# A change to a kernel

A Trainium2 kernel in Tile. Each change is traced through the code before it is run; then its result is given, and at the end why.

## The inputs

From the reference program:

~~~python
D_MODEL = 1024
BATCH = 1
SEQ = 256
DEPTH = 2
EPS = 1e-6
GLA_HEADS = 4
GLA_DK = 128
GLA_DV = 256
GLA_GATE_RANK = 16
GLA_GATE_TAU = 16.0
GLA_CHUNK = 64
GLA_PROJ = GLA_HEADS * (2 * GLA_DK + 2 * GLA_DV) + GLA_GATE_RANK
SWA_HEADS = 16
SWA_KV_HEADS = 4
SWA_GROUP = SWA_HEADS // SWA_KV_HEADS
SWA_HEAD_DIM = 64
SWA_WINDOW = 128
SWA_BLOCK = 128
ROT_DIM = SWA_HEAD_DIM // 4
ROPE_THETA = 500000.0
PEER_HEADS = 8
PEER_N_KEYS = 128
PEER_EXPERTS = PEER_N_KEYS * PEER_N_KEYS
PEER_TOPK = 16
PEER_QDIM = 256
PEER_BLOCK = 128
CHUNK = 64
Q_BLOCK = 128
D_FF = 4 * D_MODEL
A_HEADS = 4
A_DQK = 128
A_DV = D_MODEL // A_HEADS
B_HEADS = 8
B_NOPE = 128
B_ROPE = 64
B_VDIM = D_MODEL // B_HEADS
B_QLORA = 384
B_KVLORA = 256
ROPE_THETA_2 = 10000.0
N_A = DEPTH // 2
N_B = DEPTH - N_A
A_PROJ = A_HEADS * (2 * A_DQK + A_DV) + D_MODEL + 2 * A_HEADS
_drawn_inputs = setup_inputs
def setup_inputs(seed=0):
    out = dict(first_inputs(seed))
    for name, value in second_inputs(seed + 1).items():
        if name != "x":
            out[name + "_2"] = value
    return out
def setup_inputs(seed=0):
    import zlib
    import numpy as np
    out = dict(_drawn_inputs(seed))
    spreads = {}
    factors = {'norm_g': 3.314,
     'gla_b_g2': 4.359,
     'gla_norm_g': 7.062,
     'kv_mod_b': 6.407,
     'kv_norm_g': 8.0,
     'swa_sinks': 8.0,
     'mod_b_2': 2.682,
     'norm_g_2': 3.094,
     'a_head_norm_2': 8.0,
     'b_q_norm_2': 8.0,
     'kv_mod_b_2': 8.0,
     'kv_norm_2': 8.0,
     'kv_lora_norm_2': 8.0}
    for name, (base, spread) in spreads.items():
        noise = np.random.default_rng([zlib.crc32(name.encode()), seed]).standard_normal(out[name].shape)
        drawn = base * np.exp(spread * noise) if base else spread * noise
        out[name] = __import__('jax').numpy.asarray(drawn.astype(out[name].dtype))
    for name, factor in factors.items():
        out[name] = (out[name] * factor).astype(out[name].dtype)
    return out
~~~

## The kernel

This version passes the check below. Parts that the changes do not touch are left out, as marked.

~~~python
from collections import deque
from contextlib import ExitStack
import numpy as np
import concourse.bass as bass
import concourse.tile as tile
from concourse import act_sets, mybir
from concourse._compat import with_exitstack
F32 = mybir.dt.float32
F32R = mybir.dt.float32r
I32 = mybir.dt.int32
U32 = mybir.dt.uint32
AF = mybir.ActivationFunctionType
ALU = mybir.AluOpType
X = mybir.AxisListType.X
PSUM = bass.MemoryType.PSUM
TABLES = {n: i for i, n in enumerate(act_sets.set_names())}
T = 256
D = 1024
KD = D // 128
# ... lines 20 to 42 left out
def _constants():
# ... lines 44 to 48 left out
    def rot(head, half):
# ... lines 50 to 55 left out
    out["rot1"] = rot(64, 8)
    out["rot2"] = rot(64, 32)
# ... lines 58 to 71 left out
    out["sel"] = sel.reshape(128, 512)
# ... lines 73 to 85 left out
def _om(w):
    k, n = w.shape
    w = w.reshape(k // 128, 128, n // 128, 128)
    return [w[:, :, j].transpose(1, 0, 2).reshape(128, k) for j in range(n // 128)]
def _kom(w):
    k, n = w.shape
    b = w.reshape(k // 128, 128, n // 128, 128).transpose(1, 0, 2, 3).reshape(128, -1)
    return [b[:, i:i + 1024] for i in range(0, b.shape[1], 1024)]
def _km(w):
    return [w[k:k + 128] for k in range(0, w.shape[0], 128)]
def _pad(w, n):
    return np.concatenate([w, np.zeros((w.shape[0], n - w.shape[1]), w.dtype)], 1)
def _weight_chunks(a):
    c = []
    def zipped(*lists):
        return [x for group in zip(*lists) for x in group]
    w = a["gla_w_in"][0]
    c += zipped(_km(w[:, 2048:3072]), _km(w[:, 1024:2048]))
    c += _om(_pad(w[:, 3072:3088], 128))
# ... lines 105 to 111 stand in the diff
        r += [v[:, j] for j in range(128)]
# ... lines 113 to 138 stand in the diff
    c += _km(w[:, 1024:2048])
    c += _om(np.repeat(w[:, 3072:3080], 32, axis=1))
    c += zipped(_om(w[:, 512:1024]), _om(w[:, :512]))
    og = w[:, 2048:3072].reshape(4, 2, 128, 2, 512).transpose(3, 0, 2, 1, 4)
    c += [og[e, i].reshape(128, 1024) for e in range(2) for i in range(4)]
    c += _km(a["a_w_out_2"][0])
    c += ffn(0)
    wd = a["w_dkv_2"]
    c += _kom(np.concatenate([wd, wd[:, 256:320]], 1))
    c += _kom(a["b_w_qa_2"][0])
    wu = a["w_ukv_2"].reshape(256, 8, 256)
    kn = _om(wu[:, :, :128].reshape(256, 1024))
    c += [np.concatenate(kn[4 * i:4 * i + 4], 1) for i in range(2)]
    c += _km(wu[:, :, 128:].reshape(256, 1024))
    wb = a["b_w_qb_2"][0].reshape(384, 8, 192)
    for j in range(4):
        rope = np.concatenate([wb[:, 2 * j, 128:], wb[:, 2 * j + 1, 128:]], 1)
        c.append(np.concatenate(_om(rope) + _om(wb[:, 2 * j, :128]), 1))
        c += _om(wb[:, 2 * j + 1, :128])
# ... lines 158 to 173 left out
def _mods(base, parts):
    for q in parts:
        MOD_ORDER.extend(range(base + 8 * q, base + 8 * q + 8))
# ... lines 177 to 184 left out
def _mod_tiles(a):
    def rows(w):
        return w.T.reshape(-1, 128, D)
# ... lines 188 to 196 left out
def _columns(a):
    def col(v):
        return np.asarray(v).reshape(-1, 128).T
# ... lines 200 to 214 left out
class Stream:
    RAW, HI, LO = 3, 3, 3
    def __init__(self, k, dram):
        self.k, self.nc, self.dram = k, k.nc, dram
        self.off = [0]
        for w in WIDTHS:
            self.off.append(self.off[-1] + 128 * w)
# ... lines 222 to 231 left out
    def high(self, upto):
        while self.nh < min(upto, len(WIDTHS)):
            i, w = self.nh, WIDTHS[self.nh]
            t = self.k.wpool.tile([128, 1024], F32R, name="whi", bufs=self.HI)
            self.nc.scalar.copy(t[:, :w], self.raw[i][:, :w])
            self.hi[i] = t
            self.nh += 1
    def low(self, upto):
        while self.nl < min(upto, len(WIDTHS)):
            i, w = self.nl, WIDTHS[self.nl]
            t = self.k.wpool.tile([128, 1024], F32R, name="wlo", bufs=self.LO)
            self.nc.vector.tensor_sub(t[:, :w], self.raw.pop(i)[:, :w], self.hi[i][:, :w].bitcast(F32))
            self.lo[i] = t
            self.nl += 1
    def prepare(self, ahead=0):
        i = self.at + ahead
        self.high(i + self.HI)
        self.low(i + self.LO)
        self.load(i + self.LO + self.RAW)
    def next(self, budget=1400, prepare=True):
        i = self.at
        if prepare:
            self.prepare()
            self.k.pump(budget)
        self.at += 1
        return self.hi.pop(i), self.lo.pop(i)
class Region:
    def __init__(self, ap):
        self.ap, self.at, self.tags = ap, 0, {}
    def tile(self, shape, dtype, name=None, tag=None, bufs=1):
        n = int(np.prod(shape[1:]))
        key = tag or name
        if key not in self.tags:
            self.tags[key] = ([self.cut(n) for _ in range(bufs)], [0])
# ... lines 266 to 271 stand in the diff
        self.at += n
        return t
class Stats:
    def __init__(self, k, pool, dim, n, name=None):
        self.k, self.pool, self.dim, self.n, self.name = k, pool, dim, n, name
        self.seen, self.squares, self.ready, self.first = 0, deque(), deque(), True
        self.ss = k.pw([128, T])
    def add(self, src):
        q = self.pool.tile([128, T], F32, name="sq", tag="sq", bufs=6)
        self.k.nc.scalar.activation(q, src, AF.Square)
        self.squares.append((self.seen, q))
        self.seen += 1
    def pairs(self, lag=0):
        while self.squares and self.squares[0][0] + lag < self.seen:
# ... lines 286 to 294 left out
            self.ready.append((i, q))
    def sums(self):
        while self.ready:
            i, q = self.ready.popleft()
            self.k.nc.tensor.matmul(self.ss, self.k.ones, q, start=self.first, stop=i == self.n - 1,
                                    skip_group_check=True)
            self.first = False
    def close(self):
# ... lines 303 to 306 left out
        r = k.keep.tile([128, T], F32, name="r", tag="r") if self.name is None else \
            self.pool.tile([128, T], F32, name=self.name, tag=self.name)
        nc.scalar.activation(r, self.ss, AF.Ln, scale=1.0 / self.dim, bias=k.eps)
        nc.scalar.activation(r, r, AF.Exp, scale=-0.5)
        return r
class Kernel:
    def __init__(self, ctx, tc, ins, out, dump=None, stop=None):
# ... lines 314 to 317 left out
        self.live = []
# ... lines 319 to 339 left out
        for _ in self.mod_gen or ():
# ... lines 341 to 350 left out
    def col(self, name, i=0, n=1):
        o = COLS[name][0] + i
        return self.cols[:, o:o + n]
# ... lines 354 to 358 left out
    def pw(self, shape):
        return self.psum.tile(shape, F32, name="w", tag="w", bufs=4)
    def pacc(self):
        return [self.psum.tile([128, 512], F32, name="acc", tag="acc", bufs=4) for _ in range(4)]
# ... lines 363 to 371 left out
    def linear(self, out, x, chunk, n=KD, at=0):
        wh, wl = chunk
# ... lines 374 to 376 left out
    def linears(self, outs, x, each=lambda: None):
        n = len(outs)
        for c in range(n):
            wh, wl = self.w.next()
            for i in range(8):
                k, j = divmod(8 * c + i, n)
                s = slice(i * 128, (i + 1) * 128)
                self.mm3(outs[j], (wh[:, s], wl[:, s]), (x[0][:, k], x[1][:, k]), k == 0, k == KD - 1)
            each()
    def accumulate(self, acc, chunk, x, first, last, each=lambda d: None):
        wh, wl = chunk
# ... lines 388 to 393 left out
    def tokens(self, acc, x, chunk, k, first, last):
        wh, wl = chunk
# ... lines 396 to 402 left out
    def mods(self, lo, hi, pool, bufs, ahead=2, each=False, c=None):
# ... lines 404 to 414 left out
        if c is not None and not each:
            self.act_c()
        for i in range(lo, hi):
# ... lines 418 to 420 left out
            self.nc.vector.scalar_tensor_tensor(t, t, 1.0, self.cact, op0=ALU.mult, op1=ALU.mult,
                                                accum_out=self.modc[:, n:n + 1])
            if each:
                self.nc.vector.tensor_add(self.modc[:, n:n + 1], self.modc[:, n:n + 1], self.col("modb", n))
            elif n % 8 == 7:
                self.nc.vector.tensor_add(self.modc[:, n - 7:n + 1], self.modc[:, n - 7:n + 1],
                                          self.col("modb", n - 7, 8))
# ... lines 428 to 441 left out
    def rstd(self, pool, srcs, dim, name, between):
        st = Stats(self, pool, dim, len(srcs), name)
        for s in srcs:
            st.add(s)
        between()
        return st.close()
    def x_stats(self, pool, update=lambda d: None):
        st = Stats(self, pool, D, KD)
        for d in range(KD):
            update(d)
            st.add(self.x[:, d])
            if d % 2:
                st.pairs(2)
        self.r = st.close()
    def gain(self, pool, sc, g, name):
        a = pool.tile([128, 8], F32, name=name, tag=name)
        self.nc.vector.scalar_tensor_tensor(a, self.modc[:, sc:sc + 8], 1.0, g, op0=ALU.add,
                                            op1=ALU.mult)
        return a
    def pair(self, pool, n, name, bufs=1):
        return (pool.tile([128, n, T], F32R, name=name + "h", tag=name + "h", bufs=bufs),
# ... lines 463 to 475 stand in the diff
        t = pool.tile([128, T], F32, name="nt", tag="nt", bufs=3)
        nc.vector.scalar_tensor_tensor(t, s, a, r, op0=ALU.mult, op1=ALU.mult)
        if b is None:
            nc.scalar.copy(h[0][:, d], t)
        else:
            nc.scalar.activation(h[0][:, d], t, AF.Identity, bias=b)
        if between is not None:
            between()
        def low():
            hi = h[0][:, d].bitcast(F32)
            if b is None:
                nc.vector.tensor_sub(h[1][:, d], t, hi)
            else:
                nc.vector.scalar_tensor_tensor(h[1][:, d], t, b, hi, op0=ALU.add, op1=ALU.subtract)
        return low
    def xs(self):
        return [self.x[:, d] for d in range(KD)]
    def split(self, pool, src, shape, name, bufs=2):
        h = pool.tile(shape, F32R, name=name + "h", tag=name + "h", bufs=bufs)
        l = pool.tile(shape, F32R, name=name + "l", tag=name + "l", bufs=bufs)
        self.nc.scalar.copy(h, src)
        self.nc.vector.tensor_sub(l, src, h.bitcast(F32))
        return h, l
    def evacuate(self, acc, dst):
        for i, (a, d) in enumerate(zip(acc, dst)):
            (self.nc.vector.tensor_copy if i % 2 else self.nc.scalar.copy)(d, a)
    def add_gated(self, pool, acc, x, g, first=False):
        chunk = self.w.next(prepare=False)
        st = Stats(self, pool, D, KD)
        def each(d):
            self.nc.vector.scalar_tensor_tensor(self.x[:, d], self.part(acc, d), self.modc[:, g + d:g + d + 1],
                                                self.x[:, d], op0=ALU.mult, op1=ALU.add)
            st.add(self.x[:, d])
            if d % 2:
                st.pairs(2)
        self.accumulate(acc, chunk, x, first, True, each)
        self.r = st.close()
    def add_sandwich(self, pool, acc, x, g, gn, last=False):
        nc = self.nc
        gg = pool.tile([128, 8], F32, name="gg", tag="gg")
        nc.vector.tensor_mul(gg, self.modc[:, g:g + 8], gn)
        chunk = self.w.next(prepare=False)
        st = Stats(self, pool, D, KD, "ry")
        def each(d):
            st.add(self.part(acc, d))
            if d % 2:
                st.pairs(2)
        self.accumulate(acc, chunk, x, False, True, each)
        ry = st.close()
# ... lines 525 to 543 left out
        nc.vector.tensor_scalar(a, a, self.col(inv), None, op0=ALU.mult)
# ... lines 545 to 560 left out
        nc.scalar.activation(c, a, AF.Sin, scale=0.5)
# ... lines 562 to 566 left out
    def rotate(self, pool, ps, rot, cos, sin, outs, scale=1.0):
        nc = self.nc
        xs = pool.tile([128, T], F32, name="rx", tag="rx", bufs=3)
        nc.scalar.copy(xs, ps)
        yield
        p = self.pw([128, T])
        nc.tensor.matmul(p, rot, xs, start=True, stop=True)
        t = pool.tile([128, T], F32, name="rt", tag="rt", bufs=2)
        nc.vector.tensor_mul(t, p, sin)
        nc.vector.tensor_mul(xs, xs, cos)
        for part, dst in outs:
            nc.vector.tensor_add(dst[part], xs[part], t[part])
        yield
    def run(self):
        nc, tc, ctx = self.nc, self.tc, self.ctx
        self.wpool = ctx.enter_context(tc.tile_pool(name="wpool", bufs=1))
        self.keep = ctx.enter_context(tc.tile_pool(name="keep", bufs=1))
        self.psum = ctx.enter_context(tc.tile_pool(name="psum", bufs=1, space=PSUM))
# ... lines 585 to 591 left out
        self.modc = self.keep.tile([128, 224], F32, name="modc")
# ... lines 593 to 609 left out
    def step(self):
        for g in list(self.live):
            try:
                next(g)
            except StopIteration:
                self.live.remove(g)
    def head_norm(self, P, o, scale, ss):
        junk = P.tile([128, 256], F32, name="junk", tag="junk", bufs=2)
        self.nc.scalar.activation(junk, o, AF.Square, scale=scale, accum_out=ss)
    def head_rstd(self, rr, ss):
        nc = self.nc
        nc.scalar.activation(rr, ss, AF.Ln, scale=1.0 / 256, bias=self.eps)
        nc.scalar.activation(rr, rr, AF.Exp, scale=-0.5)
# ... lines 623 to 654 left out
    def gla(self):
        with self.tc.tile_pool(name="gla", bufs=1, reuse_waits="tile") as P:
            self._gla(P)
    def _gla(self, P):
# ... lines 659 to 663 left out
        for _ in range(3):
# ... lines 665 to 668 left out
        og, acc = [self.pw([128, 512]) for _ in range(4)], self.pacc()
        ga = P.tile([128, 8], F32, name="ga")
        for k in range(KD):
# ... lines 672 to 679 left out
            low = self.normed_tile(P, self.x[:, k], self.r, ga[:, k:k + 1], self.modc[:, k:k + 1], h, k,
# ... lines 681 to 795 left out
        acc = self.pacc()
        starts = {1: [gates(0)], 2: [gates(1)], 6: [head(0)], 7: [head(1)], 8: [head(2)], 9: [head(3)]}
        for n in range(19):
            if n == 7:
                self.mod_rate = 1.75
            if n < 9:
                p = self.pw([128, T])
                self.linear(p, h, w.next())
                if n == 0:
                    nc.scalar.copy(gl, p)
                elif n % 2:
                    nc.scalar.copy(ks[:, n // 2], p)
                else:
                    nc.scalar.activation(qs[:, n // 2 - 1], p, AF.Copy, scale=128.0 ** -0.5)
            elif n < 12:
                self.pump(0)
            else:
                i = n - 12
                self.accumulate(acc, w.next(), (oT[0][:, i], oT[1][:, i]), i == 0, False)
            self.live += starts.get(n, [])
            self.step()
        self.finish_mods()
        self.add_gated(P, acc, (oT[0][:, 7], oT[1][:, 7]), 16)
    def peer(self, l):
        nc, tc, w = self.nc, self.tc, self.w
        base = 48 * l
        with tc.tile_pool(name=f"peer{l}", bufs=1, reuse_waits="tile") as Q:
            AG = Q.tile([128, 128, T], F32, name="AG")
            with tc.tile_pool(name=f"peeru{l}", bufs=1, reuse_waits="tile") as P:
                self._peer_u(P, AG, l, base)
            if l == 0:
                self.late = self.later.enter_context(tc.tile_pool(name="rope1", bufs=1, side="right"))
            with tc.tile_pool(name=f"peerv{l}", bufs=1, reuse_waits="tile") as P:
# ... lines 829 to 831 left out
                for j in range(127):
                    if j == 16 and l == 0:
                        self.rotary = [self.late.tile([128, T], F32, name=n) for n in ("cos", "sin")]
                        scratch = [AG[:, i] for i in range(3)]
                        scratch[0] = scratch[0].bitcast(I32)
                        self.bg.append(self.rope("inv1", *self.rotary, scratch))
                    if j == 2:
                        self.start_mods(mods, 0.62 if l == 0 else 0.5)
                    while ahead < min(128, j + 2):
                        wp[ahead] = self.split(P, AG[:, ahead], [128, T], "W", 3)
                        ahead += 1
                    self.accumulate(acc, w.next(), wp.pop(j), j == 0, False)
                self.finish_mods()
                self.tables("natural_log_exp_and_others")
# ... lines 846 to 855 stand in the diff
        t4 = lambda n, name, dt=F32: Z.tile([128, n], dt, name)
        bhsk = lambda t: t.rearrange("p (b h s k) -> p b h s k", b=2, h=8, s=2)
        sk = t4(256, "sk").rearrange("p (s n) -> p s n", s=2)
        nc.sync.dma_start(sk, self.ins["subkeys"][l])
        V, I, If = bhsk(t4(512, "V")), bhsk(t4(512, "I", U32)), bhsk(t4(512, "If"))
        C = t4(256, "C").rearrange("p (b h k) -> p b h k", b=2, h=8)
        CI = t4(256, "CI", U32).rearrange("p (b h k) -> p b h k", b=2, h=8)
        CJ = t4(64, "CJ", U32).rearrange("p (s b k) -> p s b k", s=2, b=2)
# ... lines 864 to 867 left out
        sm = t4(32, "sm").rearrange("p (n b h) -> p n b h", n=2, b=2)
        gT = P.tile([128, 2, T], F32, name="gT")
        iT = P.tile([128, 2, T], F32, name="iT")
        iota16 = self.iota[:, None, 0:16].to_broadcast([128, 16, 16])
        wide = [128, 16, 16]
        def best(items):
            n = (len(items) and items[0][2].shape[-1]) + 70
# ... lines 875 to 886 left out
        def topk_head(hd):
            yield from best([(V[:, b, hd, s], I[:, b, hd, s], S[:, b, hd, s])
                             for b in range(2) for s in range(2)])
            for b in range(2):
                nc.vector.tensor_tensor(cand[:, b].rearrange("p (a k) -> p a k", a=16),
                                        V[:, b, hd, 0, :, None].to_broadcast(wide),
                                        V[:, b, hd, 1, None, :].to_broadcast(wide), op=ALU.add)
# ... lines 894 to 901 left out
            for n, (s, b) in enumerate(each):
                nc.vector.tensor_tensor(eq[:, n], PA[:, s, b, :, None].to_broadcast(wide), iota16,
                                        op=ALU.is_equal)
            yield 1350
            for n, (s, b) in enumerate(each):
# ... lines 907 to 912 left out
        def topk_end():
# ... lines 914 to 927 left out
            for b in range(2):
# ... lines 929 to 933 left out
                nc.scalar.copy(gT[:, 0, t], p[:, 0])
                nc.scalar.activation(gT[:, 1, t], p[:, 0], AF.Copy, scale=-1.0)
                nc.scalar.copy(iT[:, 0:2, t], p[:, 1:3])
# ... lines 937 to 939 left out
        def place():
            iota4 = self.iota[:, None, :].to_broadcast([128, 4, 128])
            made = {}
            for n in range(T // 4 + 2):
                if n >= 2:
                    m, d = n - 2, done["tiles"]
                    dst = AG[:, :, 4 * m:4 * m + 4].rearrange("p i t -> p t i")
# ... lines 947 to 954 left out
                if n < T // 4:
                    o1 = P.tile([128, 4, 128], F32, name="o1", tag="o1", bufs=2)
                    o2 = P.tile([128, 4, 128], F32, name="o2", tag="o2", bufs=2)
                    s = slice(4 * n, 4 * n + 4)
                    nc.vector.tensor_tensor(o1, iota4, iT[:, 0, s, None].to_broadcast([128, 4, 128]),
                                            op=ALU.is_equal)
                    t = 4 * n + 3
                    nc.vector.tensor_scalar(o2[:, 3], self.iota, iT[:, 1, t:t + 1], gT[:, 0, t:t + 1],
                                            op0=ALU.is_equal, op1=ALU.mult)
                    for u in range(3):
                        t = 4 * n + u
                        nc.scalar.activation(o2[:, u], self.iota, AF.Abs, scale=-1.0,
                                             bias=iT[:, 1, t:t + 1])
                    for u in range(3):
                        t = 4 * n + u
                        nc.scalar.activation(o2[:, u], o2[:, u], AF.Relu, scale=gT[:, 1, t:t + 1],
                                             bias=gT[:, 0, t:t + 1])
                    made[n] = (o1, o2)
                yield 1e9
        def query(i, p):
            q = Z.tile([128, T], F32, "q", bufs=3)
            nc.scalar.copy(q, p)
            yield
            ps = self.pw([128, 2, 128])
            for b in range(2):
                nc.tensor.matmul(ps[:, b], q[:, b * 128:(b + 1) * 128], sk[:, i % 2], start=True, stop=True)
            nc.scalar.copy(S[:, :, i // 2, i % 2], ps)
            if i % 2:
                self.bg.append(topk_head(i // 2))
                if i == 15:
# ... lines 985 to 997 stand in the diff
            self.step()
        def evac(j, p):
            n = done["tokens"]
            if n < T:
                nc.scalar.activation(AG[:, j, n:], p[:, n:], AF.Gelu)
            if n:
                ge = P.tile([128, T], F32, name="ge", tag="ge", bufs=2)
                nc.scalar.activation(ge[:, :n], p[:, :n], AF.Gelu)
                nc.vector.tensor_mul(AG[:, j, :n], AG[:, j, :n], ge[:, :n])
            done["tiles"] = j + 1
        prev = None
        for j in range(128):
            if j == 90:
                self.finish(TK)
            if TK not in self.bg and not self.live and PL is not None:
                if next(PL, None) is None:
                    PL = None
            ch = w.next()
            p = self.pw([128, T])
            self.linear(p, h, ch)
            self.step()
            if prev is not None:
# ... lines 1020 to 1022 left out
        for _ in PL or ():
            pass
    def swa(self):
        with self.tc.tile_pool(name="swa", bufs=1, reuse_waits="tile") as P:
            self._swa(P)
        self.later.close()
    def _swa(self, P):
        nc, w = self.nc, self.w
        rot = self.const("rot1", P)
        mask = self.const("swa", P)
        kz = P.tile([128, 4, T], F32, name="kz")
        nc.gpsimd.memset(kz, 0.0)
        vz = P.tile([128, 4, 2, 128], F32, name="vz")
# ... lines 1036 to 1071 stand in the diff
                ps = self.pw([128, 384])
                nc.tensor.matmul(ps[:, 0:128], q[:, 0:128], kz[:, kv + e, 0:128], start=True, stop=True)
                nc.tensor.matmul(ps[:, 128:384], q[:, 128:256], kz[:, kv + e], start=True, stop=True)
                nc.vector.scalar_tensor_tensor(sm[:, e], ps, 0.125, mask, op0=ALU.mult, op1=ALU.add)
            yield from self.softmax(P, sm, st, [self.col("sinks", hd) for hd in heads])
            pT = yield from self.transposed(P, sm)
            po = self.pw([128, T])
            for e in range(2):
                nc.tensor.matmul(po[:, :128], vz[:, kv + e, 0], pT[e][:, 0], start=e == 0, stop=e == 1)
            for e in range(2):
                nc.tensor.matmul(po[:, 128:], vz[:, kv + e, 0], pT[e][:, 1], start=e == 0, stop=False)
                nc.tensor.matmul(po[:, 128:], vz[:, kv + e, 1], pT[e][:, 2], start=False, stop=e == 1)
# ... lines 1084 to 1098 stand in the diff
                self.accumulate(acc, w.next(), (oT[0][:, i], oT[1][:, i]), i == 0, False)
            self.step()
        assert not self.live
        self.add_gated(P, acc, (oT[0][:, 7], oT[1][:, 7]), 48 + 16)
    def softmax(self, P, sm, st, sinks):
        nc = self.nc
        rm = st[:, :, 0:3]
        parts = [(e, b, (slice(0, 128), slice(128, 384))[b]) for e in range(2) for b in range(2)]
        nc.vector.tensor_reduce(rm, sm.rearrange("p e (m k) -> p e m k", m=3), axis=X, op=ALU.max)
        nc.vector.tensor_tensor(rm[:, :, 1:2], rm[:, :, 1:2], rm[:, :, 2:3], op=ALU.max)
        if sinks is not None:
            for e in range(2):
                nc.vector.tensor_scalar(rm[:, e, 0:2], rm[:, e, 0:2], sinks[e], None, op0=ALU.max)
            for e in range(2):
                nc.vector.tensor_scalar(st[:, e, 8:10], rm[:, e, 0:2], sinks[e], -1.0, op0=ALU.subtract,
                                        op1=ALU.mult)
        nc.vector.tensor_scalar(st[:, :, 4:6], rm[:, :, 0:2], -1.0, None, op0=ALU.mult)
        yield
        for e, b, s in parts:
            nc.scalar.activation(sm[:, e, s], sm[:, e, s], AF.Exp, bias=st[:, e, 4 + b:5 + b],
                                 accum_out=st[:, e, 6 + b:7 + b])
        if sinks is not None:
            nc.scalar.activation(st[:, :, 8:10], st[:, :, 8:10], AF.Exp)
            nc.vector.tensor_add(st[:, :, 6:8], st[:, :, 6:8], st[:, :, 8:10])
        nc.vector.reciprocal(st[:, :, 10:12], st[:, :, 6:8])
        yield
        for e, b, s in parts:
            nc.scalar.activation(sm[:, e, s], sm[:, e, s], AF.Copy, scale=st[:, e, 10 + b:11 + b])
        yield
    def transposed(self, P, sm):
        nc, out = self.nc, []
        for e in range(2):
            pt = self.pw([128, 3, 128])
            for m in range(3):
                nc.tensor.transpose(pt[:, m], sm[:, e, m * 128:(m + 1) * 128], self.ident)
            t = P.tile([128, 3, 128], F32, name="pT", tag="pT", bufs=4)
            nc.scalar.copy(t, pt)
            out.append(t)
        yield
        return out
    def final_norm(self):
        nc = self.nc
        with self.tc.tile_pool(name="fin", bufs=1, reuse_waits="tile") as P:
            r = self.r
            self.r = None
            def update(d):
                nc.vector.scalar_tensor_tensor(self.x[:, d], self.x[:, d], self.col("final_g", d), r,
                                               op0=ALU.mult, op1=ALU.mult)
            self.x_stats(P, update)
    def mlstm(self):
        self.late = self.later.enter_context(self.tc.tile_pool(name="rope2", bufs=1, side="right"))
        self.rotary = [self.late.tile([128, T], F32, name=n) for n in ("cos", "sin")]
        scratch = [self.late.tile([128, T], d, name=n) for n, d in (("pi", I32), ("a", F32), ("k", F32))]
        with self.tc.tile_pool(name="mlstm", bufs=1, reuse_waits="tile") as P:
            self._mlstm(P, scratch)
    def _mlstm(self, P, scratch):
# ... lines 1155 to 1161 stand in the diff
        nc.gpsimd.memset(reset, 1.0)
        nc.gpsimd.memset(reset[:, :, 0:1], 0.0)
        low = P.tile([128, 4, 64], F32, name="low")
        nc.gpsimd.memset(low, 0.0)
        nc.gpsimd.memset(low[:, :, 0:1], -3.0e38)
        kd = P.tile([128, H, 2, 2, 128], F32, name="kd")
        nc.gpsimd.memset(kd, 0.0)
        qz = P.tile([128, H, 2, 2, 128], F32, name="qz")
# ... lines 1170 to 1193 left out
        oT = self.pair(P, 8, "oT")
        def gates():
            nc.scalar.activation(A, fp, AF.Abs)
            nc.scalar.activation(A, A, AF.Exp, scale=-1.0)
            nc.scalar.activation(A, A, AF.Ln, bias=self.one)
            yield
            nc.vector.scalar_tensor_tensor(flat(fp), flat(fp), 0.0, flat(A), op0=ALU.min, op1=ALU.subtract)
            nc.vector.tensor_tensor_scan(out=flat(B), data0=flat(reset), data1=flat(fp), initial=0.0,
                                         op0=ALU.mult, op1=ALU.add)
            nc.vector.tensor_sub(A, ip, B)
            nc.vector.tensor_tensor_scan(out=flat(M), data0=flat(low), data1=flat(A), initial=-3.0e38,
# ... lines 1205 to 1207 left out
            mb = mp[:, 0:4, None].to_broadcast([128, 4, 64])
            nc.vector.tensor_tensor(M, M, mb, op=ALU.max)
            nc.vector.tensor_tensor(wk, A, M[:, :, 63:64].to_broadcast([128, 4, 64]), op=ALU.subtract)
# ... lines 1211 to 1281 left out
        acc = self.pacc()
        for k in range(KD):
            self.tokens(acc, h, w.next(), k, k == 0, k == KD - 1)
            if k == 0:
                self.start_mods(self.mods(168, 190, P, 4, 3, c="c2"), 0.8)
                self.bg.append(self.rope("inv2", *self.rotary, scratch))
# ... lines 1288 to 1290 left out
        for n in range(10):
            p = self.pw([128, T])
            self.linear(p, h, w.next())
            i = n // 2 - 1
            if n < 2:
                nc.scalar.activation(flat((ip, fp)[n]), p, AF.Identity, bias=self.col("gates_b", n))
            elif n % 2 == 0:
                nc.scalar.copy(ks[:, i], p)
            else:
                nc.scalar.activation(qs[:, i], p, AF.Copy, scale=128.0 ** -0.5)
            if n in starts:
                self.live.append(starts.pop(n))
            self.step()
        for e in range(2):
            acc = [self.psum.tile([128, 512], F32, name="acc", tag="acc", bufs=4) for _ in range(2)]
            for c in range(4):
                wh, wl = w.next()
                for kk in range(2):
                    k, s = 2 * c + kk, slice(512 * kk, 512 * kk + 512)
                    for b in range(2):
                        t = slice(b * 128, (b + 1) * 128)
                        for m, (x, y) in enumerate(((0, wh), (0, wl), (1, wh))):
                            nc.tensor.matmul(acc[b], h[x][:, k, t], y[:, s], start=k == 0 and m == 0,
                                             stop=k == KD - 1 and m == 2, skip_group_check=True)
                n = 10 + 4 * e + c
                if n in starts:
                    self.live.append(starts.pop(n))
                self.step()
# ... lines 1319 to 1322 left out
            self.live += [gated(2 * e), gated(2 * e + 1)]
        acc = self.pacc()
        for i in range(7):
            self.accumulate(acc, w.next(), (oT[0][:, i], oT[1][:, i]), i == 0, False)
            self.step()
        assert not self.live
        self.finish_mods()
        self.add_sandwich(P, acc, (oT[0][:, 7], oT[1][:, 7]), 112 + 16, self.col("norm_g2", 8, 8))
    def ffn(self, l):
        nc, w = self.nc, self.w
# ... lines 1333 to 1352 stand in the diff
                self.accumulate(acc, w.next(), y.popleft(), j == 0, False)
            self.finish_mods()
            self.add_sandwich(P, acc, y.popleft(), base + 40, self.col("norm_g2", 32 * l + 24, 8), l == 1)
    def mla(self):
        with self.tc.tile_pool(name="mla", bufs=1, reuse_waits="tile") as P:
            self._mla(P)
        self.later.close()
    def _mla(self, P):
        nc, w = self.nc, self.w
        rot = self.const("rot2", P)
        mask = self.const("mla", P)
        kr = P.tile([128, 2, T], F32, name="kr")
# ... lines 1365 to 1377 stand in the diff
        self.step()
        st = Stats(self, P, 256, 2, "rk")
        for i in range(2):
            st.add(ck[:, i])
# ... lines 1382 to 1388 stand in the diff
            nc.scalar.copy(qa[:, i], outs[i])
            st.add(qa[:, i])
        kn = P.tile([128, 8, T], F32, name="kn")
        for i in range(2):
            ch = w.next()
            for j in range(4):
                p = self.pw([128, T])
                self.linear(p, cn, ch, 2, 2 * j)
# ... lines 1397 to 1403 stand in the diff
            self.tokens(acc, cn, w.next(), k, k == 0, k == 1)
        self.evacuate(acc, [v[:, b, 512 * e:512 * e + 512] for b in range(2) for e in range(2)])
        oT = self.pair(P, 8, "oT")
        scale = 192.0 ** -0.5
        def attend(j, p, q2):
            qr = P.tile([128, T], F32, name="qr", tag="qr", bufs=3)
            yield from self.rotate(P, p, rot, cos, sin, [(slice(0, 128), qr)])
            sm = P.tile([128, 2, 384], F32, name="sm", tag="sm", bufs=4)
            st = P.tile([128, 2, 12], F32, name="st", tag="st", bufs=4)
            for e in range(2):
                hd = 2 * j + e
                ps = self.pw([128, 384])
                nc.tensor.matmul(ps[:, 0:128], q2[:, e, 0:128], kn[:, hd, 0:128], start=True, stop=False)
                nc.tensor.matmul(ps[:, 0:128], qr[:, 0:128], kr[:, e, 0:128], start=False, stop=True)
                nc.tensor.matmul(ps[:, 128:384], q2[:, e, 128:256], kn[:, hd], start=True, stop=False)
                nc.tensor.matmul(ps[:, 128:384], qr[:, 128:256], kr[:, e], start=False, stop=True)
                nc.vector.scalar_tensor_tensor(sm[:, e], ps, scale, mask, op0=ALU.mult, op1=ALU.add)
            yield from self.softmax(P, sm, st, None)
            pT = yield from self.transposed(P, sm)
            for e in range(2):
                hd = 2 * j + e
                s = slice(hd * 128, (hd + 1) * 128)
                po = self.pw([128, T])
                nc.tensor.matmul(po[:, :128], v[:, 0, s], pT[e][:, 0], start=True, stop=True)
                nc.tensor.matmul(po[:, 128:], v[:, 0, s], pT[e][:, 1], start=True, stop=False)
                nc.tensor.matmul(po[:, 128:], v[:, 1, s], pT[e][:, 2], start=False, stop=True)
                nc.scalar.copy(oT[0][:, hd], po)
                nc.vector.tensor_sub(oT[1][:, hd], po, oT[0][:, hd].bitcast(F32))
            yield
        for j in range(4):
            q2 = P.tile([128, 2, T], F32, name="q2", tag="q2", bufs=3)
            ch = w.next()
            pr = self.pw([128, T])
            self.linear(pr, qn, ch, 3, 0)
            p = self.pw([128, T])
            self.linear(p, qn, ch, 3, 3)
            self.live.append(attend(j, pr, q2))
            self.step()
            nc.scalar.copy(q2[:, 0], p)
            p = self.pw([128, T])
            self.linear(p, qn, w.next(), 3, 0)
            nc.scalar.copy(q2[:, 1], p)
            self.step()
        acc = self.pacc()
        for j in range(7):
            self.accumulate(acc, w.next(), (oT[0][:, j], oT[1][:, j]), j == 0, False)
            self.step()
        assert not self.live
        self.add_sandwich(P, acc, (oT[0][:, 7], oT[1][:, 7]), 160 + 16, self.col("norm_g2", 40, 8))
# ... lines 1453 to 1482 left out
~~~

## The check

Each version is built for the chip and then run in the instruction-level simulator with its race detector on. The run must end, and the outputs must be finite and agree with the reference within bounds. A version can fail by a data race, a semaphore race, a deadlock, NaN or inf, wrong values, a read of memory that it has not written, or a refusal by the build. The simulator fills memory that was never written with NaN and refuses most reads of bytes that still belong to an earlier tile. Tile gives a tile its slot at its first write; tiles of one tag take their slots in the order in which the code first writes them, while other ready work may be reordered; a deadlock over slots is found when the kernel is built.

## Change 1, to the kernel above

~~~diff
--- before.py
+++ after.py
@@ -105,7 +105,7 @@
     c += zipped(_om(w[:, 512:1024]), _om(w[:, :512]))
     c += _km(a["gla_w_out"][0])
     def peer(l):
-        r = _kom(a["peer_w_q"][l][:, :256]) + _om(a["peer_w_q"][l][:, 256:])
+        r = _kom(a["peer_w_q"][l][:, :384]) + _om(a["peer_w_q"][l][:, 384:])
         u = a["peer_u"][l].reshape(128, 128, 8, 128)
         v = a["peer_v"][l].reshape(128, 128, 1024)
         r += [u[:, j].transpose(2, 1, 0).reshape(128, 1024) for j in range(128)]
@@ -113,26 +113,24 @@
         return r
     c += peer(0)
     kv = a["kv_w"]
-    vw = kv[:, 256:].reshape(2, 4, 128, 256)
-    c += [vw[i].transpose(1, 0, 2).reshape(128, 1024) for i in range(2)]
-    c += _kom(kv[:, :256])
+    c += _kom(kv)
     heads = []
     for j in range(8):
         lo = 8 * (j // 4) + j % 4
         heads += [lo, lo + 4]
     wq = a["swa_w_q"][0].reshape(D, 16, 64)[:, heads].reshape(D, D)
     wo = a["swa_w_out"][0].reshape(16, 64, D)[heads].reshape(D, D)
-    c += _kom(wq[:, :256]) + _om(wq[:, 256:])
+    c += _kom(wq[:, :384]) + _om(wq[:, 384:])
     c += _km(wo)
     c += peer(1)
     def ffn(l):
         w1 = a["ffn_w1_2"][l]
-        r = _kom(w1[:, :256])
+        r = _kom(w1[:, :384])
         w1 = _om(w1)
         w2 = _km(a["ffn_w2_2"][l])
         for j in range(32):
-            if j + 2 < 32:
-                r.append(w1[j + 2])
+            if j + 3 < 32:
+                r.append(w1[j + 3])
             r.append(w2[j])
         return r
     w = a["a_w_in_2"][0]
@@ -266,6 +264,8 @@
         tiles, at = self.tags[key]
         at[0] += 1
         t = tiles[at[0] % bufs]
+        if len(shape) == 3:
+            t = t.rearrange("p (a b) -> p a b", a=shape[1])
         return t if dtype == F32 else t.bitcast(dtype)
     def cut(self, n):
         t = self.ap[:, self.at:self.at + n]
@@ -463,13 +463,34 @@
                 pool.tile([128, n, T], F32R, name=name + "l", tag=name + "l", bufs=bufs))
     def normed(self, pool, srcs, r, a, b, name):
         nc = self.nc
-        h = self.pair(pool, len(srcs), name) if isinstance(name, str) else name
+        n = srcs.shape[1]
+        h = self.pair(pool, n, name) if isinstance(name, str) else name
         late = None
-        for d, s in enumerate(srcs):
-            late = self.normed_tile(pool, s, r, a[:, d:d + 1], None if b is None else b[:, d:d + 1], h, d, late)
-            if d == 3:
+        def low(s, f):
+            nc.vector.tensor_sub(h[1][:, s], f, h[0][:, s].bitcast(F32))
+        d = 0
+        for m in (1, 1, 2, 2, 2):
+            m = min(m, n - d)
+            if m <= 0:
+                break
+            s = slice(d, d + m)
+            u = pool.tile([128, 2, T], F32, name="nu", tag="nu", bufs=2)[:, :m]
+            f = pool.tile([128, 2, T], F32, name="nf", tag="nf", bufs=3)[:, :m]
+            nc.vector.tensor_tensor(u, srcs[:, s], r[:, None, :].to_broadcast([128, m, T]), op=ALU.mult)
+            for i in range(m):
+                k = d + i
+                if b is None:
+                    nc.scalar.activation(f[:, i], u[:, i], AF.Copy, scale=a[:, k:k + 1])
+                else:
+                    nc.scalar.activation(f[:, i], u[:, i], AF.Identity, scale=a[:, k:k + 1], bias=b[:, k:k + 1])
+            nc.scalar.copy(h[0][:, s], f)
+            if late is not None:
+                low(*late)
+            late = (s, f)
+            d += m
+            if d == 4 and n == KD:
                 self.w.prepare()
-        late()
+        low(*late)
         return h
     def normed_tile(self, pool, s, r, a, b, h, d, between=None):
         nc = self.nc
@@ -846,10 +867,10 @@
                 self.add_gated(P, acc, wp.pop(127), base + 40)
     def _peer_u(self, P, AG, l, base):
         nc, w = self.nc, self.w
-        R = Region(AG[:, 0:8].rearrange("p a t -> p (a t)"))
+        R = Region(AG[:, 0:10].rearrange("p a t -> p (a t)"))
         a = self.gain(P, base + 32, self.col("norm_g", 16 * l + 8, 8), "pa")
         h = self.pair(P, KD, "h")
-        self.normed(R, self.xs(), self.r, a, self.modc[:, base + 24:base + 32], h)
+        self.normed(R, self.x, self.r, a, self.modc[:, base + 24:base + 32], h)
         tail = AG[:, 90:128].rearrange("p a t -> p (a t)")
         S = tail[:, 0:4096].rearrange("p (b h s n) -> p b h s n", b=2, h=8, s=2)
         Z = Region(tail[:, 4096:])
@@ -985,13 +1006,13 @@
                     self.bg.append(TK)
             yield
         TK, PL = topk_end(), place()
-        outs = [self.pw([128, T]) for _ in range(2)]
+        outs = [self.pw([128, T]) for _ in range(3)]
         self.linears(outs, h)
         self.tables("gelu_and_others")
         for i, p in enumerate(outs):
             self.live.append(query(i, p))
             self.step()
-        for i in range(2, 16):
+        for i in range(3, 16):
             p = self.pw([128, T])
             self.linear(p, h, w.next(1800))
             self.live.append(query(i, p))
@@ -1036,36 +1057,34 @@
         nc.gpsimd.memset(vz, 0.0)
         a1 = self.gain(P, 104, self.col("kv_norm_g", 0, 8), "ka")
         a2 = self.gain(P, 56, self.col("norm_g", 16, 8), "qa")
-        hk = self.normed(P, self.xs(), self.r, a1, self.modc[:, 96:104], "hk")
-        pv = self.pw([128, 2, T])
+        hk = self.normed(P, self.x, self.r, a1, self.modc[:, 96:104], "hk")
+        outs = [self.pw([128, T]) for _ in range(4)]
+        self.linears(outs, hk)
+        h = self.normed(P, self.x, self.r, a2, self.modc[:, 48:56], "h")
+        cos, sin = self.rotary
         for i in range(2):
-            wh, wl = w.next()
-            for kk in range(4):
-                k = 4 * i + kk
-                s = slice(kk * 256, (kk + 1) * 256)
+            self.live.append(self.rotate(P, outs[i], rot, cos, sin, [(slice(0, 64), kz[:, 2 * i]),
+                                                                     (slice(64, 128), kz[:, 2 * i + 1])]))
+        self.step()
+        vs = P.tile([128, 2, T], F32, name="vs")
+        for i in range(2):
+            nc.scalar.copy(vs[:, i], outs[2 + i])
+        def values():
+            for i in range(2):
+                p = self.pw([128, 2, 128])
                 for b in range(2):
-                    t = slice(b * 128, (b + 1) * 128)
-                    for n, (x, y) in enumerate(((hk[0], wh), (hk[0], wl), (hk[1], wh))):
-                        nc.tensor.matmul(pv[:, b], x[:, k, t], y[:, s],
-                                         start=k == 0 and b == 0 and n == 0, stop=k == KD - 1 and n == 2,
-                                         skip_group_check=True)
-        h = self.normed(P, self.xs(), self.r, a2, self.modc[:, 48:56], "h")
-        outs = [self.pw([128, T]) for _ in range(2)]
-        self.linears(outs, hk)
-        cos, sin = self.rotary
-        for g in range(4):
-            c = 64 * (g % 2)
-            nc.scalar.copy(vz[:, g, :, c:c + 64], pv[:, :, g * 64:(g + 1) * 64])
-        for i, p in enumerate(outs):
-            self.live.append(self.rotate(P, p, rot, cos, sin, [(slice(0, 64), kz[:, 2 * i]),
-                                                               (slice(64, 128), kz[:, 2 * i + 1])]))
-        self.step()
+                    nc.tensor.transpose(p[:, b], vs[:, i, b * 128:(b + 1) * 128], self.ident)
+                for g in range(2):
+                    c = slice(64 * g, 64 * g + 64)
+                    nc.scalar.copy(vz[:, 2 * i + g, :, c], p[:, :, c])
+                yield
+        self.live.append(values())
         oT = self.pair(P, 8, "oT")
         def attend(j, p):
             q = P.tile([128, T], F32, name="q", tag="q", bufs=4)
             yield from self.rotate(P, p, rot, cos, sin, [(slice(0, 128), q)])
-            sm = P.tile([128, 2, 384], F32, name="sm", tag="sm", bufs=4)
-            st = P.tile([128, 2, 12], F32, name="st", tag="st", bufs=4)
+            sm = P.tile([128, 2, 384], F32, name="sm", tag="sm", bufs=5)
+            st = P.tile([128, 2, 12], F32, name="st", tag="st", bufs=5)
             kv = 2 * (j // 4)
             heads = (8 * (j // 4) + j % 4, 8 * (j // 4) + j % 4 + 4)
             for e in range(2):
@@ -1084,15 +1103,17 @@
             nc.scalar.copy(oT[0][:, j], po)
             nc.vector.tensor_sub(oT[1][:, j], po, oT[0][:, j].bitcast(F32))
             yield
-        outs = [self.pw([128, T]) for _ in range(2)]
+        outs = [self.psum.tile([128, T], F32, name="acc", tag="acc", bufs=4) for _ in range(3)]
         self.linears(outs, h, self.step)
         self.live += [attend(j, outs[j]) for j in range(2)]
         self.step()
         acc = self.pacc()
-        for n in range(2, 15):
+        for n in range(3, 15):
             if n < 8:
                 p = self.pw([128, T])
                 self.linear(p, h, w.next())
+                if n == 3:
+                    self.live.append(attend(2, outs[2]))
                 self.live.append(attend(n, p))
             else:
                 i = n - 8
@@ -1155,7 +1176,7 @@
         nc, w = self.nc, self.w
         H = 4
         a = self.gain(P, 120, self.col("norm_g2", 0, 8), "ma")
-        h = self.normed(P, self.xs(), self.r, a, self.modc[:, 112:120], "h")
+        h = self.normed(P, self.x, self.r, a, self.modc[:, 112:120], "h")
         cmask = self.const("cmask", P)
         sel = self.const("sel", P)
         reset = P.tile([128, 4, 64], F32, name="reset")
@@ -1333,20 +1354,20 @@
         base = 112 + 48 * l
         with self.tc.tile_pool(name=f"ffn{l}", bufs=1, reuse_waits="tile") as P:
             a = self.gain(P, base + 32, self.col("norm_g2", 32 * l + 16, 8), "fa")
-            h = self.normed(P, self.xs(), self.r, a, self.modc[:, base + 24:base + 32], "h")
+            h = self.normed(P, self.x, self.r, a, self.modc[:, base + 24:base + 32], "h")
             def square(p):
                 z = P.tile([128, T], F32, name="z", tag="z", bufs=2)
                 nc.scalar.activation(z, p, AF.Relu)
                 nc.vector.tensor_mul(z, z, z)
-                return self.split(P, z, [128, T], "y", 3)
-            outs = [self.pw([128, T]) for _ in range(2)]
+                return self.split(P, z, [128, T], "y", 4)
+            outs = [self.pw([128, T]) for _ in range(3)]
             self.linears(outs, h)
             y = deque(square(p) for p in outs)
             acc = self.pacc()
             for j in range(31):
                 if j == 1 and l == 0:
                     self.start_mods(self.mods(190, 224, P, 5, 4, c="c2"), 0.62)
-                if j + 2 < 32:
+                if j + 3 < 32:
                     p = self.pw([128, T])
                     self.linear(p, h, w.next())
                     y.append(square(p))
@@ -1365,13 +1386,13 @@
         nc.gpsimd.memset(kr, 0.0)
         a1 = self.gain(P, 216, self.col("kv_norm2", 0, 8), "ka")
         a2 = self.gain(P, 168, self.col("norm_g2", 32, 8), "qa")
-        hk = self.normed(P, self.xs(), self.r, a1, self.modc[:, 208:216], "hk")
+        hk = self.normed(P, self.x, self.r, a1, self.modc[:, 208:216], "hk")
         outs = [self.pw([128, T]) for _ in range(3)]
         self.linears(outs, hk)
         ck = P.tile([128, 2, T], F32, name="ck")
         for i in range(2):
             nc.scalar.copy(ck[:, i], outs[i])
-        h = self.normed(P, self.xs(), self.r, a2, self.modc[:, 160:168], "h")
+        h = self.normed(P, self.x, self.r, a2, self.modc[:, 160:168], "h")
         cos, sin = self.rotary
         self.live.append(self.rotate(P, outs[2], rot, cos, sin, [(slice(0, 64), kr[:, 0]),
                                                                  (slice(64, 128), kr[:, 1])]))
@@ -1382,7 +1403,7 @@
         outs = [self.pw([128, T]) for _ in range(2)] + [self.pacc()[0][:, :T]]
         self.linears(outs, h, self.step)
         rk = st.close()
-        cn = self.normed(P, [ck[:, i] for i in range(2)], rk, self.col("kv_lora", 0, 2), None, "cn")
+        cn = self.normed(P, ck, rk, self.col("kv_lora", 0, 2), None, "cn")
         qa = P.tile([128, 3, T], F32, name="qa3")
         st = Stats(self, P, 384, 3, "rq")
         for i in range(3):
@@ -1397,7 +1418,7 @@
                 nc.scalar.copy(kn[:, 4 * i + j], p)
             if i == 0:
                 rq = st.close()
-                qn = self.normed(P, [qa[:, i] for i in range(3)], rq, self.col("b_q_norm", 0, 3), None, "qn")
+                qn = self.normed(P, qa, rq, self.col("b_q_norm", 0, 3), None, "qn")
         v = P.tile([128, 2, D], F32, name="v")
         acc = self.pacc()
         for k in range(2):
~~~

### Trace

1. Hunks in order.
 - Weight order: `_kom` over 384 columns for peer, SWA q and ffn. The whole `kv` goes through `_kom`.
 - `Region.tile`: 3-D shapes are rearranged.
 - `normed`: rewritten with tags `nu` (2 bufs) and `nf` (3 bufs), sliced by 1, 1, 2, 2, 2.
 - `_peer_u`: Region of 10 AG rows, three `outs` in PSUM tag `w`.
 - `_swa`: `outs` of four `w` tiles, `vs`, `values()`, tags `sm`/`st` at 5, q `outs` in tag `acc`, loop from 3.
 - `_mlstm`, `ffn`, `_mla`: new `normed` arguments. ffn also runs three ahead with `y` at 4 bufs.

2. Do the chunk counts agree with their consumers?
 - Peer: 1024x384 gives 24 blocks, so 3 chunks, plus 1664/128 = 13. `linears` takes 3 and `range(3, 16)` takes 13.
 - kv: 32 blocks give 4 chunks, and `linears` over four outs takes 4.
 - SWA q: 3 + 5, and n = 3..7 takes 5. `wo` gives 8: n = 8..14 takes 7 and `add_gated` one.
 - ffn: 3, then `w1[j + 3]` before `w2[j]`, as the loop reads them. The block index k*n+j matches `divmod(8 * c + i, n)`.

3. `normed` trips for n = 8: slices 0:1, 1:2, 2:4, 4:6, 6:8, with `prepare` at d = 4. For n = 2 the third m is 0 and breaks. For n = 3 the widths are 1, 1, 1. An `f` tile lives through the next trip's `low(*late)`, so two of three slots are held. `u` ends at its activations. Copy with an AP scale and Identity with AP scale and bias are operand forms ACTIVATE takes: the Trainium skill's ScalarE page allows `[128,1]` pointer scale and bias. `tensor_sub` reads `f` and the bitcast high part, both written by then. The arithmetic equals the old formula up to rounding.

4. Does the Region hold the new tags? `nu` needs 2*512 = 1024 floats and `nf` 3*512 = 1536, in total 2560. `AG[:, 0:10]` has 10*256 = 2560, an exact fit. Any other cut from `R` would be in lines left out.

5. Peer PSUM: outs occupy three of four `w` slots. Query 0's `ps` takes the fourth at the second step. Query 1's takes outs[0]'s slot, whose copy to `q` was issued two steps earlier. The i = 3 linear takes a slot already copied out of. No cycle. In ffn, `y` holds four pairs at most: three waiting plus the new one before `popleft`; four buffers serve.

6. SWA kv: four outs fill tag `w`. The first `self.step()` copies outs[0] and outs[1] to `rx`, and `vs` takes outs[2] and outs[3]. During the three q `linears` steps, c = 0 runs both rotations and `values` i = 0; c = 1 runs `values` i = 1. The transpose puts tokens on partitions and V columns free. `vz[:, 2 * i + g, :, c]` gets shape [128, 2, 64], the old placement. kz and vz are complete before any attend starts.

7. Stages of one `attend`, one per `next`:
 - s0 copies `rx`
 - s1 rotates into `q`
 - s2 scores and maxima
 - s3 Exp
 - s4 scaling
 - s5 transposes
 - s6 `po` and `nc.scalar.copy(oT[0][:, j], po)`, then `yield`
 - s7 ends

 Steps: t = 0 is the `self.step()` before `acc`, then n = 3 is t = 1, n = 4 is t = 2, up to n = 7 at t = 5, n = 8 at t = 6. Attends 0 and 1 start at t = 0, 2 and 3 at t = 1, 4 at t = 2, 7 at t = 5.

8. Are five `sm` enough? `sm` is written at s2 and last read at s5. Attend 4 writes at t = 4 into the fifth slot. Attend 5 writes at t = 5 after attend 0's transposes, which come first in the list. Attend 7 at t = 7 takes attend 2's, read at t = 6. `pT` holds four at t = 5, and attends 0 and 1 read theirs at t = 6 before attends 2 and 3 write. Enough.

9. PSUM slots at n = 4: p is 0, attend 0's scores 1 and 2, attend 1's 3 and 4. Number 4 waits for one of these to be released; p's release is by attend 4's `rx` copy, later in code. That copy depends only on its linear and on an `rx` slot freed at t = 1, so it is independent ready work. `outs[2]` in `acc` is read at n = 3, ahead of the accumulators' first write at n = 8.

10. Is `oT` written before `accumulate` reads it? At n = 8, i = 0, the code runs `self.accumulate(acc, w.next(), (oT[0][:, i], oT[1][:, i]), ...)` first and `self.step()` after. Attend 0 reaches s6 at t = 6, which is the step at the end of n = 8. The matmuls reading `oT[0][:, 0]` and `oT[1][:, 0]` are therefore traced before the copy and `tensor_sub` that write them.
 In the old loop, n = 2..7 gave six steps, so s6 fell at the end of n = 7, just in time. Starting at 3 removes one step, and adding attend 2 inside n = 3 does not add one.

11. Could something else advance attend 0? The three steps inside `linears(outs, h, self.step)` come before `self.live += [attend(...)...]`. `pump` is left out, but live generators yield no cost, while background ones yield a number such as 1350, and the printed `step` alone calls `next` on live. The old assertion fits too: attend 7 then ended at t = 13, exactly n = 14. Nor does another line write `oT`: `self.pair(P, 8, "oT")` only declares it, and attends 0 and 1 are its first writers, at t = 6. At the read the tile has had no write at all. Tile orders by traced accesses, so the later write cannot become the source of the earlier read.

12. Later reads: i = 1 at n = 9 follows t = 6; i = 2 and 3 follow t = 7; i = 6 at n = 14 follows attend 6's t = 10. Only index 0 is early. Attend 7 ends at t = 12, n = 14, so the assertion holds.

13. Weighing: the other changes close. The early read of `oT[:, 0]` is certain on every schedule, in both high and low parts. It should show as a read of memory never written; a refusal at build over a tile without a slot is the lesser possibility, and NaN in the sums would be only its consequence.

Verdict before the run: it reads memory that it has not written, or goes out of bounds (chance of passing: 5 in 100).

### Result

The version read memory that it had not written, or went out of bounds.

~~~text
RuntimeError: Attempt to read data for sbuf tensor oTh_12661 (id: 1626) accessed memory that's potentially conflicting with
  - AG_1444 (line 844, id: 217)
~~~

## Trying a fix

Step 10 found it: `oTh_12661`, the high half of `oT` in `_swa`, is read while still unwritten, on bytes of `AG_1444`, made at line 844. Attends 0 and 1 need their lost step back before the loop; the `oT` users in `_mlstm` and `_mla` lost none.

~~~diff
--- before.py
+++ after.py
@@ -1108,4 +1108,5 @@
         self.live += [attend(j, outs[j]) for j in range(2)]
         self.step()
+        self.step()
         acc = self.pacc()
         for n in range(3, 15):
~~~

Attends 0 and 1 now write `oT` at the end of n = 7, before the read at n = 8; the later attends keep their steps. Five `sm` and four `pT` still suffice. At n = 3, 5 and 6 a fourth score or transpose tile waits for a slot, freed by the read of an earlier such tile if not by `p`'s copy into a free `rx`, as the old loop already did at n = 3. The main risk is a later fault in `_mlstm`, `ffn` or `_mla` that the early stop hid. Chance of passing: 88 in 100.

The patched version passed the check.

The run bears out that the read came too early and that one more advance before the loop cures it. That this holds on every schedule follows from the code, where the write is now traced before the read, and not from the one run. The version was not run on a chip. "Attends 0 and 1 need their lost step back" overstates: only attend 0 needed it, since `oT[0][:, 1]` is read at n = 9. The patch puts the second advance of both attends ahead of n = 3's `linear` in the code. A `self.step()` ahead of `accumulate` would be another place; it was not run.

## Why change 1 failed

Tile orders accesses as the code traces them, so a write traced after a read cannot feed it. The count of advances is read from the code, and both runs bear it out. Before the change, the trip n = 2 supplied the advance that kept attend 0's write ahead. A chip would be harmed too: head pair 0 would be multiplied from leftover bytes.

The trace in hindsight. Steps 7 and 10 decided it: seven advances needed, six given before the read. Step 4's exact fit recounts to 2560. Step 9's read of `outs[2]` at n = 3 holds, since attend 2's first advance is the step ending that trip. Step 11 leans on `pump`, which is left out; the result bears that reading out. The patched version keeps everything else in the change, the three-block query included, so the doubts of steps 3 to 9 are settled for the check.

To carry over. When a change moves work out of a loop whose trips advance generators, count the advances left before the first read of what a generator writes, against the yields that stand before its write. The write needs one advance more than those yields: here six yields stand before it, so six advances were one too few.
